# A change to a kernel

A Trainium2 kernel in raw Bass. Each change is traced through the code before it is run; then its result is given, and at the end why.

## The inputs

From the reference program:

~~~python
D_MODEL = 1024
BATCH = 1
SEQ = 1024
DEPTH = 1
DEC_BATCH = 8
DEC_SEQ = 4
PAST_LEN = 4096
PAGE_SIZE = 128
HEAD_DIM = 64
ATT_HEADS = 8
ATT_KV_HEADS = 2
ATT_REP = ATT_HEADS // ATT_KV_HEADS
CMP_BLOCK = 32
CMP_STRIDE = 16
CMP_HIDDEN = 64
SEL_BLOCK = 64
SEL_TOPN = 16
WINDOW = 512
SEL_Q_BLOCK = 64
WIN_Q_BLOCK = 128
N_BUCKETS = 32
MAX_DISTANCE = 128
SSD_HEADS = 8
SSD_HEAD_DIM = 64
SSD_GROUPS = 2
SSD_REP = SSD_HEADS // SSD_GROUPS
SSD_STATE = 64
SSD_CONV = 4
SSD_CHUNK = 128
D_ATT = ATT_HEADS * HEAD_DIM
D_SSD = SSD_HEADS * SSD_HEAD_DIM
D_MIX = D_ATT + D_SSD
D_KV = ATT_KV_HEADS * HEAD_DIM
D_CONV = D_SSD + 2 * SSD_GROUPS * SSD_STATE
D_FF = ((8 * D_MODEL // 3 + 255) // 256) * 256
OFF_KV = D_ATT
OFF_GATE = OFF_KV + 6 * D_KV
OFF_Z = OFF_GATE + 3 * ATT_HEADS
OFF_XBC = OFF_Z + D_SSD
OFF_DT = OFF_XBC + D_CONV
D_IN = OFF_DT + SSD_HEADS
RMS_EPS = 1e-6
SEL_FORCE = 1e30
kernel_name = 'hymba_nsa_ssd_step'
~~~

The reference program's inputs, by name, type and shape:

~~~text
x_prompt: float32 [1, 1024, 1024]
x_sample: float32 [8, 4, 1024]
cache_k_cmp: float32 [1, 320, 128, 2, 64]
cache_v_cmp: float32 [1, 320, 128, 2, 64]
cache_k_sel: float32 [1, 320, 128, 2, 64]
cache_v_sel: float32 [1, 320, 128, 2, 64]
cache_k_win: float32 [1, 8, 512, 2, 64]
cache_v_win: float32 [1, 8, 512, 2, 64]
state_conv: float32 [1, 8, 3, 768]
state_ssm: float32 [1, 8, 8, 64, 64]
page_table: int32 [8, 32]
norm_mix: float32 [1, 1024]
w_in: float32 [1, 1024, 2592]
q_norm: float32 [1, 64]
k_norm: float32 [1, 64]
cmp_pe: float32 [1, 2, 32, 64]
cmp_w1: float32 [1, 2, 32, 64, 64]
cmp_w2: float32 [1, 2, 64, 64]
rel_bias: float32 [32, 8]
conv_w: float32 [1, 4, 768]
conv_b: float32 [1, 768]
dt_bias: float32 [1, 8]
a_log: float32 [1, 8]
d_skip: float32 [1, 8]
ssd_norm: float32 [1, 512]
w_out: float32 [1, 1024, 1024]
norm_ffn: float32 [1, 1024]
w_gate: float32 [1, 1024, 2816]
w_up: float32 [1, 1024, 2816]
w_down: float32 [1, 2816, 1024]
~~~

## The kernel

This version passes the check below. Parts that the changes do not touch are left out, as marked.

~~~python
import math
from collections import deque, namedtuple
from contextlib import ExitStack, contextmanager
import numpy as np
import concourse.bass as bass
from concourse import mybir
from concourse.alu_op_type import AluOpType as ALU
ACT = mybir.ActivationFunctionType
AX = mybir.AxisListType
F32 = mybir.dt.float32
U32 = mybir.dt.uint32
I32 = mybir.dt.int32
P = 128
DM, SEQ, DB, DS, PAST, PAGE = 1024, 1024, 8, 4, 4096, 128
HD, NH, NG, REP = 64, 8, 2, 4
# ... lines 16 to 27 left out
NT = SEQ // P
NS = DB * DS
KT = DM // P
TOK = SEQ + NS
# ... lines 32 to 35 left out
HI, LO = 0, 1
TERMS = ((HI, HI), (HI, LO), (LO, HI))
# ... lines 38 to 60 left out
    at, out = 0, []
# ... lines 62 to 90 left out
def stage(nc, names):
    with ExitStack() as ctx:
        found = {}
        nums = []
        for name in names.split():
            count = 1
            if "*" in name:
                name, count = name.split("*")
            sems = [ctx.enter_context(nc.semaphore(f"{name}_{i}")) for i in range(int(count))]
            nums += [x.num for x in sems]
            found[name] = sems[0] if count == 1 else sems
        yield named(**found)
        with nc.Block() as block:
            @block.sync
            def _(sp):
                nums.sort()
                first = 0
                for i in range(1, len(nums) + 1):
                    if i == len(nums) or nums[i] != nums[i - 1] + 1:
                        sp.sem_clear(range(nums[first], nums[i - 1] + 1))
                        first = i
class Chain:
    def __init__(self, engine, sem):
        self.engine, self.sem, self.n = engine, sem, 0
# ... lines 115 to 119 left out
Q_RAW, Q_UNITS = 2, 4
# ... lines 121 to 124 left out
W_RING, X_RING, EV_RING, RAW_RING = 3, 3, 3, 3
PIECE = TOK // 3
# ... lines 127 to 142 left out
        at = (g * REP + 2 * rp) * BCOPIES * BIASW + 127 - p0
        sp.dma_start(m.table[p0:p0 + BCOPIES, k % 2, :, SEQ - 256:SEQ],
                     bass.AP(m.negbias_dram.tensor, at, [[BIASW - 1, BCOPIES], [BCOPIES * BIASW, 2], [1, 256]])).then_inc(sem, 16)
def stage_project(nc, io, m):
# ... lines 147 to 170 left out
    TA, TB, SUMS, SIDE = m.bank[4], m.bank[5], m.bank[6], m.bank[7]
    PROMPT_END = SEQ - 2 * PIECE
# ... lines 173 to 176 left out
    wp = a("w_in_parts", [P, W_RING, 2, KT, P], F32R)
# ... lines 178 to 204 left out
    N_CMP = SEQ // CSTRIDE
# ... lines 206 to 218 left out
    first = Region(nc, m.qT_start, m.qT_start + 2 * SEQ * 4)
# ... lines 220 to 237 left out
    FIRST_WIN = (SEQ - WIN) // P
# ... lines 239 to 242 left out
    with stage(nc, "x_loaded*3 raw_landed*3 first_landed*3 w_first w_hi w_ready x_root x_scaled x_turned u_whole u_hi u_ready projected taken_a "
# ... lines 244 to 279 left out
        with nc.Block() as block:
# ... lines 281 to 535 left out
                def u_hi(j):
                    for h in range(2):
                        act.wait_ge(s.u_whole, 2 * j + h + 1)
                        nc.scalar.activation(u[:, HI, 4 * h:4 * h + 4, j * P:j * P + rows[j]],
                                             ut_of(j)[:, 4 * h:4 * h + 4, 0:rows[j]], ACT.Copy).then_inc(s.u_hi, 1)
# ... lines 541 to 697 left out
            def _(pool):
                def w_lo(b):
# ... lines 700 to 726 left out
            def _(dve):
# ... lines 728 to 855 left out
                def normed(i):
# ... lines 857 to 861 left out
                    if which >= 6:
# ... lines 863 to 866 left out
                        end = PIECE if p < 2 else PROMPT_END
# ... lines 868 to 959 left out
def stage_ssd(nc, io, m):
# ... lines 961 to 990 left out
    cols = [slice(SEQ, TOK)] + [slice(j * P, (j + 1) * P) for j in range(NT)]
# ... lines 992 to 1297 left out
            def _(sp):
                for kv in range(2):
                    for j in range(2):
                        src = io.cmp_w1[0, kv, 16 * j:16 * (j + 1), :, :].rearrange("(q s) d h -> (s d) q h", s=2)
                        sp.dma_start(w.w1[:, kv, :, j, :], src).then_inc(s.cmp_loaded, 16)
                for b in range(0, DB, 2):
                    sp.wait_ge(s.out_taken, b + 2)
                    for i in range(4):
                        sp.dma_start(hd(io.s_ssm)[:, b:b + 2, i, :], hout[:, b:b + 2, i % 2, i // 2, :]
                                     ).then_inc(m.ssd_stored, 16)
                sp.wait_ge(s.out_taken, DB + 1)
                for i in range(4):
                    sp.dma_start(hd(io.p_ssm)[:, 0, i, :], hout[:, DB, i % 2, i // 2, :]).then_inc(m.ssd_stored, 16)
                sp.wait_ge(s.cmp_loaded, 16 * 4)
# ... lines 1312 to 1314 left out
def stage_prompt_attention(nc, io, m):
# ... lines 1316 to 1373 left out
    with stage(nc, "gates_out gates_in tables q_loaded*2 q_split zeroed table_in*2 scored prepared exp_done rated scaled turned copied_v copied_a weighted o_taken dve_c pool_c") as s:
        def copied(engine, F):
            engine.wait_ge(s.copied_a if by_act[F] else s.copied_v, copies_before[F])
        with nc.Block() as block:
# ... lines 1378 to 1411 left out
            def _(pe):
                def scores(u, i):
# ... lines 1414 to 1425 left out
                    for out, k in parts:
                        for part in (HI, LO):
                            mm = nc.tensor.matmul(out, qs[:, u % Q_UNITS, part, i % 2, :], k, start=part == HI, stop=part == LO)
                    mm.then_inc(s.scored, 1)
                def turn(v, f):
                    t, g, rp = units[v]
                    F = first_fill[v] + f
                    if F >= 3:
                        copied(pe, F - 3)
                    for k, (br, _, col, width) in enumerate(fills(v)[f]):
                        pe.wait_ge(s.scaled, 2 * v + (1 if br == SEL else 2))
                        src = psel if br == SEL else pwc
                        for r in range(2):
                            x = nc.tensor.transpose(m.bank[4 + F % 3][0:width, (2 * k + r) * P:(2 * k + r + 1) * P],
                                                    src[:, v % RING_P, r, col:col + width], c("ident"))
                    x.then_inc(s.turned, 1)
                def weigh(v, f):
                    t, g, rp = units[v]
                    F = first_fill[v] + f
                    copied(pe, F)
                    at = v % O_SLOTS * P
                    for k, (br, kt, col, width) in enumerate(fills(v)[f]):
                        x = (m.vc[0:width, g * HD:(g + 1) * HD] if br == CMP else
                             m.v[:, kt, 0 if br == SEL else 1, g * HD:(g + 1) * HD])
                        for r in range(2):
                            mm = nc.tensor.matmul(m.bank[7][64 * r:64 * r + 64, at:at + P], x, pt_slot(F)[0:width, k, r, :],
# ... lines 1452 to 1466 left out
            def copy(engine, v, f):
                F = first_fill[v] + f
                engine.wait_ge(s.turned, F + 1)
                if F >= SLOTS_P:
                    engine.wait_ge(s.weighted, F - SLOTS_P + 1)
                widths = [x[3] for x in fills(v)[f]]
                dst, src = pt_slot(F), m.bank[4 + F % 3][:, :].rearrange("p (k r q) -> p k r q", k=2, r=2)
                whole = sum(1 for x in widths if x == P)
                parts = [(dst[:, 0:whole, :, :], src[:, 0:whole, :, :])] if whole else []
                if whole < len(widths):
                    parts.append((dst[0:widths[-1], whole, :, :], src[0:widths[-1], whole, :, :]))
                for to, have in parts:
                    x = nc.scalar.activation(to, have, ACT.Copy) if by_act[F] else nc.vector.tensor_copy(to, have)
                x.then_inc(s.copied_a if by_act[F] else s.copied_v, 1)
            def region(n, keys):
                return m.psum[:, 1024 * (n % 2):1024 * (n % 2) + keys]
# ... lines 1483 to 1606 left out
def sample_order():
# ... lines 1608 to 1611 left out
    weights = lambda hb: [("weights", hb, i) for i in range(10)]
# ... lines 1613 to 1628 left out
        _, u, sh, h = chunk
# ... lines 1630 to 1636 left out
def sample_attention(nc, io, m, w):
    c = m.c
    order, chunks = sample_order(), sample_chunks()
    at = {fill: f for f, fill in enumerate(order)}
# ... lines 1641 to 1657 left out
    with stage(nc, "zeroed q_placed turned copied_v copied_a used grouped w2_in win_k_in win_v_in shifted added hidden_done projected "
# ... lines 1659 to 1661 left out
        def copied(engine, f):
# ... lines 1663 to 1670 left out
        with nc.Block() as block:
# ... lines 1672 to 1704 left out
            def _(pool):
                nc.gpsimd.memset(w.w2[:, :, :], 0.0)
                nc.gpsimd.memset(w.hid[:, 255:256], 0.0)
                nc.gpsimd.memset(w.pc[:, 255:256], 0.0)
                nc.gpsimd.memset(w.imp[:, 0:257:256], 0.0)
                nc.gpsimd.memset(w.score[:, SCORES - 1:SCORES], 2e30)
                nc.gpsimd.memset(w.q[:, :, :, :], 0.0).then_inc(s.zeroed, 1)
                for n, chunk in list(enumerate(chunks))[EARLY:]:
                    if n >= RING:
                        kind, hb, h, sh = chunks[n - RING][:4]
                        if kind == "comp":
                            pool.wait_ge(s.grouped, 4 * hb + 2 * h + sh + 1)
                        elif kind == "keys":
                            pool.wait_ge(s.turned, at["keys", hb, 4 * h + 2 * sh + 1, chunks[n - RING][4]] + 1)
                        else:
                            used(pool, "weights", hb, 4 * h + 2 * sh + 1)
                    gather(nc, io, m, n, chunk)
            @block.tensor
            def _(pe):
                def turn(f):
# ... lines 1725 to 1759 left out
                def compress(f, u, q):
# ... lines 1761 to 1768 left out
                    mm = nc.tensor.matmul(m.bank[u % 2][:, :], m.cmp.w1[:, u % 2, q, :, :].rearrange("p j h -> p (j h)"),
                                          w.fill[:, f % SLOTS, :], start=(q == 0), stop=(q == 7))
                    mm.then_inc(s.used, 1)
                def project(u):
# ... lines 1773 to 1778 left out
                    for h in range(2):
                        mm = nc.tensor.matmul(m.bank[2][:, h * P:(h + 1) * P], w.hid[:, h * P:(h + 1) * P], w.w2[:, u % 2, :],
                                              start=True, stop=True)
                    mm.then_inc(s.projected, 1)
                def score_compressed(f, hb):
# ... lines 1784 to 1788 left out
                    for b in range(B4):
                        mm = nc.tensor.matmul(m.bank[6][32 * b:32 * b + 32, 0:255], w.q[:, hb, b, :],
                                              w.kcT[:, b * 256:b * 256 + 255], start=True, stop=True)
                    mm.then_inc(s.used, 2)
                    for br, keys in enumerate((m.ksTs, m.kwTs)):
                        for b in range(B4):
                            t0 = (hb * B4 + b) * DS
                            mm = nc.tensor.matmul(m.bank[6][32 * b:32 * b + 32, 256 + DS * br:256 + DS * (br + 1)],
# ... lines 1797 to 1802 left out
                def score(f, hb, j):
# ... lines 1804 to 1811 left out
                    for b in range(B4):
                        mm = nc.tensor.matmul(m.bank[(j + 1) % 2][32 * b:32 * b + 32, :], w.q[:, hb, b, :],
                                              w.fill[:, (f - 3 + b) % SLOTS, :], start=True, stop=True)
                    mm.then_inc(s.used, 4)
                def score_window(f, hb):
# ... lines 1817 to 1819 left out
                    for b in range(B4):
                        mm = nc.tensor.matmul(m.bank[1][32 * b:32 * b + 32, :], w.q[:, hb, b, :],
# ... lines 1822 to 1831 left out
                def weigh(f, hb, i):
# ... lines 1833 to 1842 left out
                    for k in range(4):
# ... lines 1844 to 1846 left out
                        for b in range(B4):
                            mm = nc.tensor.matmul(m.bank[bank][32 * b:32 * b + 32, col:col + P],
# ... lines 1849 to 1870 left out
            def copy(engine, f):
                kind, hb, i = order[f][:3]
                engine.wait_ge(s.turned, f + 1)
                if f >= SLOTS:
                    engine.wait_ge(s.used, f - SLOTS + 1)
                bank = m.bank[3 + f % 3]
                dst = w.kcT[:, 512 * i:512 * (i + 1)] if kind == "kc" else w.fill[:, f % SLOTS, :]
                parts = [(dst, bank[:, :])]
                if kind == "weights" and i == 9:
                    parts = [(dst[:, 0:256], bank[:, 0:256]), (dst[0:DS, 256:512], bank[0:DS, 256:512])]
                for to, src in parts:
                    if ACT_FILLS[f]:
                        x = nc.scalar.activation(to, src, ACT.Copy)
                    else:
                        x = nc.vector.tensor_copy(to, src)
                x.then_inc(s.copied_a if ACT_FILLS[f] else s.copied_v, 1)
# ... lines 1887 to 2145 left out
def stage_sample_attention(nc, io, m):
# ... lines 2147 to 2166 left out
    w.top = sb("top", [P, 16])
# ... lines 2168 to 2173 left out
    w.sum = sb("row_sums_s", [P, 2, 7])
    w.rs = sb("row_scale_s", [P, 2, 3])
    sample_attention(nc, io, m, w)
def stage_finish_mixer(nc, io, m):
    c = m.c
    size = KT // 2 * QUARTER * 4
# ... lines 2180 to 2186 stand in the diff
    mT = low("mixT", [P, 2, 2, KT, P], F32R)
    x = low("x_again", [P, 3, DM])
    ss = nc.alloc_sbuf_tensor_at("ss2", [P, 6], F32, offset=low.at)
    xp = io.x_prompt.rearrange("o (n p) c -> p (o n) c", p=P)
    hp = io.h_dram[0:SEQ, :].rearrange("(n p) c -> p n c", p=P)
    n = NT + 1
# ... lines 2193 to 2195 left out
    with stage(nc, "o_loaded x_loaded*3 w_hi w_split w_split_pool turned mT_hi mT_ready mixed h_ready h_stored h_normed "
                   "h_turned u_whole u_sum u_hi u_split h_root h_rstd act_c h_early") as s:
        with nc.Block() as block:
            @block.sync
            def _(sp):
                def store(j):
                    sp.wait_ge(s.h_ready, 2 * j + 2)
# ... lines 2203 to 2227 left out
            def _(act):
                chain = Chain(act, s.act_c)
                def mix_hi(j, halves=range(2)):
                    for h in halves:
                        if j == NT or h == 1:
                            act.wait_ge(s.turned, j + h if j < NT else j + h + 1)
                        if j >= 2:
                            act.wait_ge(s.mixed, 2 * (j - 1))
                        nc.scalar.activation(mT[:, j % 2, HI, 4 * h:4 * h + 4, 0:rows[j]], mixed_T(j, h),
                                             ACT.Copy).then_inc(s.mT_hi, 1)
                def statistics(j):
                    r = rows[j]
                    act.wait_ge(s.h_ready, 2 * j + 2)
# ... lines 2241 to 2243 left out
                for k in range(KT):
# ... lines 2245 to 2248 left out
                    nc.scalar.activation(wo[:, HI, k, :], raw[:, k, :], ACT.Copy, scale=gain).then_inc(s.w_hi, 1)
                for j in range(n + 1):
                    if j + 1 < n:
                        mix_hi(j + 1)
                    if j >= 1:
                        i = j - 1
                        statistics(i)
                        for p in {5: range(7)}.get(i, ()):
# ... lines 2257 to 2262 stand in the diff
                    for k in range(first, KT):
                        i = nc.tensor.transpose(m.bank[banks[k // 4]][:, (k % 4) * P:(k % 4) * P + r],
                                                src[:, k * P:(k + 1) * P], c("ident")[0:r, 0:r])
                        if k % 4 == 3:
                            i.then_inc(sem, 1)
                def w_out_split(k):
# ... lines 2269 to 2271 left out
                    else:
                        pe.wait_ge(s.w_split, k + 1 - by_pool)
# ... lines 2274 to 2279 left out
                def turn_h(j):
                    pe.wait_ge(s.h_normed, j + 1)
                    if j >= 1:
                        pe.wait_ge(s.u_whole, 2 * j)
                    turn(x[0:rows[j], j % 3, :], rows[j], (4, 5), s.h_turned)
                turn_mix(0)
                for j in range(n):
# ... lines 2287 to 2289 left out
                    if j >= 2:
                        pe.wait_ge(s.h_ready, 2 * (j - 1))
                    for h in range(2):
                        for k in range(KT):
# ... lines 2294 to 2296 left out
                                w_out_split(k)
                            for a, b in TERMS:
                                mm = nc.tensor.matmul(m.bank[2 * (j % 2) + h][0:r, :], mT[:, j % 2, a, k, 0:r],
                                                      wo[:, b, k, h * 512:(h + 1) * 512],
                                                      start=(k == 0 and (a, b) == TERMS[0]),
                                                      stop=(k == KT - 1 and (a, b) == TERMS[-1]))
# ... lines 2303 to 2315 stand in the diff
                    for h in halves:
                        dve.wait_ge(s.mT_hi, 2 * j + h + 1)
                        nc.vector.tensor_tensor(mT[:, j % 2, LO, 4 * h:4 * h + 4, 0:rows[j]], mixed_T(j, h),
                                                mT[:, j % 2, HI, 4 * h:4 * h + 4, 0:rows[j]].bitcast(F32),
                                                ALU.subtract).then_inc(s.mT_ready, 1)
                for k in range(KT):
# ... lines 2322 to 2325 left out
                    dve.wait_ge(s.w_hi, k + 1)
# ... lines 2327 to 2331 left out
                    x_.then_inc(s.w_split, 1)
                for j in range(n + 1):
                    if j + 1 < n:
                        mix_lo(j + 1)
                    if j >= 1:
# ... lines 2337 to 2339 left out
                        for h in range(2):
                            dve.wait_ge(s.mixed, 2 * i + h + 1)
                            part = m.mix[0:r, i, h * 512:(h + 1) * 512]
                            nc.vector.tensor_tensor(part, m.bank[2 * (i % 2) + h][0:r, :],
                                                    x[0:r, i % 3, h * 512:(h + 1) * 512], ALU.add).then_inc(s.h_ready, 1)
                        dve.wait_ge(s.h_root, i + 1)
                        nc.vector.reciprocal(ss[0:r, 4 + i % 2:5 + i % 2], ss[0:r, 2 + i % 2:3 + i % 2]).then_inc(s.h_rstd, 1)
# ... lines 2347 to 2352 stand in the diff
                                dve.wait_ge(s.h_early, 32)
                            for q in range(i * P // QUARTER, (i * P + r - 1) // QUARTER + 1):
                                t0, t1 = max(i * P, q * QUARTER), min(i * P + r, (q + 1) * QUARTER)
                                x_part = nc.vector.tensor_tensor(
                                    m.u_whole[q // 2, U_WHOLE[h, q % 2]][:, :, t0 - q * QUARTER:t1 - q * QUARTER],
                                    four(m.bank[4 + h], r)[:, :, t0 - i * P:t1 - i * P],
                                    m.gffn[:, 4 * h:4 * h + 4].unsqueeze(2).broadcast_to([P, 4, t1 - t0]), ALU.mult)
                            x_part.then_inc(s.u_whole, 1)
                        if i == 4:
                            dve.wait_ge(s.u_whole, 2 * i + 2)
                        for k in {4: range(5)}.get(i, ()):
                            p, a, b, op = U_SUMS[k]
                            if k >= 3:
# ... lines 2366 to 2371 stand in the diff
                            nc.vector.tensor_tensor(lo[:, :, :], m.u_whole[0, PRODUCTS[p]][:, :, :], m.u[0, PRODUCTS[p], HI][:, :, :].bitcast(F32),
                                                    ALU.subtract).then_inc(s.u_split, 1)
FT = DFF // P
QUARTER = TOK // 4
PRODUCTS = (1, 3, 5, 4, 2, 6, 7)
U_WHOLE = {(0, 0): 2, (0, 1): 6, (1, 0): 7, (1, 1): 5}
# ... lines 2378 to 2386 stand in the diff
D_STEPS = len(DOWN) * PAIRS
D_SLOTS, D_EARLY = 8, 4
D_W = {1: ((0, 0), (1, 1), ALU.add), 2: ((0, 0),), 3: ((0, 1), (1, 1), ALU.subtract), 4: ((1, 0), (0, 0), ALU.subtract), 5: ((1, 1),),
       6: ((0, 0), (0, 1), ALU.add), 7: ((1, 0), (1, 1), ALU.add)}
# ... lines 2391 to 2397 stand in the diff
SUMS_BEFORE = [sum(len(pieces) == 3 for _, pieces in W_TILES[:w]) for w in range(len(W_TILES) + 1)]
DRAINED = [sum(len(D_INTO[DOWN[k // 4]]) for k in range(tile + 1)) for tile in range(4 * len(DOWN))]
def g_block(i, p):
    return (i - 1) * PAIRS + p
def place_token_sums(nc, m, u0, u1_low, u1, u1_last):
    kh = KT // 2
    size = kh * QUARTER * 4
    m.u, m.u_whole = {}, {}
# ... lines 2406 to 2409 left out
    for k, i in enumerate(range(1, 8)):
        for part in (HI, LO):
            put(0, i, part, u0 + (2 * k + part) * size)
    for k, i in enumerate((2, 5, 6)):
        put(1, i, LO, u1_low + k * size)
    rest = [(i, part) for i in range(1, 8) for part in (HI, LO) if not (part == LO and i in (2, 5, 6, 7))]
    for k, (i, part) in enumerate(rest):
        put(1, i, part, u1 + k * size)
# ... lines 2418 to 2436 stand in the diff
    e = mid("silu_gate", [P, 2, 2, 2 * QUARTER])
    s5, s2 = mid("five", [P, QUARTER]), mid("two", [P, QUARTER])
    c12, c21 = low("c_12", [P, QUARTER]), low("c_21", [P, QUARTER])
    pairs = PAIRS
    last = pairs - 1
# ... lines 2442 to 2448 stand in the diff
        f, k = f_k
        return raw[side][:, kh * k:kh * k + kh, f * P:(f + 1) * P]
    def whole_w(side, p):
        return w_whole[side, p][:, :, :]
    def at(t, mul, add):
        reg, off = t
        v = off * mul + add
        return v if reg is None else reg * mul + v
    def over_pairs(engine, turn):
        turn((None, 0), True)
# ... lines 2459 to 2465 stand in the diff
        with nc.Block() as block:
            @block.sync
            def _(sp):
                def load(t, side):
                    sp.dma_start(raw[side][:, :, :], sides[side][:, :, t, :].rearrange("p c o q -> p (c o) q")
                                 ).then_inc(s.landed[side], 16)
# ... lines 2472 to 2479 left out
                def store_first(t):
                    sp.wait_ge(s.g_ready, at(t, 8, 8))
                    to_block(t, 3, e[:, 0, 0, 0:NC]).then_inc(s.plain_stored, 16)
                    store_rest(t, 0).then_inc(s.plain_stored, 16)
                def store_second(t):
                    sp.wait_ge(s.g_ready, at(t, 8, 12))
# ... lines 2486 to 2495 left out
                def turn(t, more):
                    if more:
                        following = slice(t[1] + 1, t[1] + 2) if t[0] is None else bass.ds(t[0] + t[1] + 1, 1)
                        sp.wait_ge(s.w_split, at(t, 14, 7))
                        load(following, 0)
                        sp.wait_ge(s.w_split, at(t, 14, 14))
                        load(following, 1)
                    store_first(t)
                    if not more:
                        sp.wait_ge(s.m_done, 28 * pairs - 7)
                        sp.wait_ge(s.plain_stored, 32 * last)
                        down_first_loads(sp, s, d)
                        sp.wait_ge(s.m_done, 28 * pairs)
                        down_second_loads(sp, s, d)
                    store_second(t)
# ... lines 2511 to 2514 left out
            def _(act):
                def hi(t, side, p):
                    i = PRODUCTS[p]
                    if i in W_PLAIN:
                        if side == 0 and opening(t):
                            act.wait_ge(m.gate_in, 16)
                        if not opening(t):
                            act.wait_ge(s.landed[side], at(t, 16, 16 * side))
                            act.wait_ge(s.m_done, at(t, 28, 14 * side - 21 + p + 1))
                        elif side == 1:
                            act.wait_ge(s.landed[side], 16)
                        src = piece(side, W_PLAIN[i])
                    else:
                        act.wait_ge(s.w_sum, at(t, 10, 5 * side + [q for q in PRODUCTS if q in W_SUMS].index(i) + 1))
                        src = whole_w(side, p)
                    nc.scalar.activation(wp[side, p][:, HI, :, :], src, ACT.Copy).then_inc(s.w_hi, 1)
                def copy(t, side, tg, i):
                    n = 3 if i == 5 else 5
                    act.wait_ge(s.m_done, at(t, 28, 14 * side + 7 * tg + n))
                    act.wait_ge(s.c_done, at(t, 32, 16 * side + 8 * tg + (10 if i == 5 else 12)))
                    nc.scalar.activation((s5 if i == 5 else s2)[:, :], bank(tg, i), ACT.Copy).then_inc(s.copied, 1)
                def silu(t, tg):
                    act.wait_ge(s.c_done, at(t, 32, 16 + 8 * tg + 8))
# ... lines 2538 to 2556 stand in the diff
                    hi(t, 1, 1)
                    copy(t, 0, 1, 2)
                    for p in range(2, 4):
                        hi(t, 1, p)
                    silu(t, 0)
# ... lines 2562 to 2564 left out
                def turn(t, more):
                    for side in range(2):
                        if side == 0 and opening(t):
                            first_gate(t)
                            continue
                        for tg in range(2):
                            early, late = ((0, 1), (2, 3)) if tg == 0 else ((4,), (5, 6))
                            for ps, i in ((early, 5), (late, 2)):
                                if side == 0 or more:
                                    for p in ps:
                                        hi(t if side == 0 else (t[0], t[1] + 1), 1 - side, p)
                                copy(t, side, tg, i)
                                if side == 1 and tg == 1 and not more:
                                    step = 0 if i == 5 else 1
                                    down_w_hi(nc, act, s, d, step)
# ... lines 2580 to 2586 stand in the diff
            @block.tensor
            def _(pe):
                def turn(t):
# ... lines 2590 to 2616 stand in the diff
                    a, b, op = W_SUMS[PRODUCTS[p]]
                    if side == 0 and opening(t):
                        dve.wait_ge(m.gate_in, 16)
                    else:
                        dve.wait_ge(s.landed[side], at(t, 16, 16 * side))
                    if not opening(t):
                        dve.wait_ge(s.m_done, at(t, 28, 14 * side - 21 + p + 1))
                    nc.vector.tensor_tensor(whole_w(side, p), piece(side, a), piece(side, b), op).then_inc(s.w_sum, 1)
                def w_lo(t, side, p):
                    i = PRODUCTS[p]
                    dve.wait_ge(s.w_hi, at(t, 14, 7 * side + p + 1))
                    src = piece(side, W_PLAIN[i]) if i in W_PLAIN else whole_w(side, p)
                    nc.vector.tensor_tensor(wp[side, p][:, LO, :, :], src, wp[side, p][:, HI, :, :].bitcast(F32),
                                            ALU.subtract).then_inc(s.w_split, 1)
                def weights(t, side):
# ... lines 2632 to 2641 stand in the diff
                    dve.wait_ge(s.u_hi, p + 1)
                    nc.vector.tensor_tensor(m.u[1, i, LO][:, :, :], m.u_whole[1, i][:, :, :],
                                            m.u[1, i, HI][:, :, :].bitcast(F32), ALU.subtract).then_inc(s.u_split, 1)
                def one_set(t, side, tg, work):
                    base = lambda n: at(t, 32, 16 + 16 * side + 8 * tg + n)
                    multiplied = lambda n: dve.wait_ge(s.m_done, at(t, 28, 14 * side + 7 * tg + n))
                    done = lambda n: dve.wait_ge(s.c_done, base(n))
                    scaled = lambda n: dve.wait_ge(s.g_ready, at(t, 8, 4 * tg + 4 + n))
# ... lines 2650 to 2652 left out
                    def combine(out, x, y, op):
                        nc.vector.tensor_tensor(out, x, y, op).then_inc(s.c_done, 1)
                    def times(n, i, j, x):
                        g = e[:, tg, i, j * QUARTER:(j + 1) * QUARTER]
                        done(n)
                        nc.vector.tensor_tensor(g, g, x, ALU.mult).then_inc(s.g_ready, 1)
                    part = lambda i, j: e[:, tg, i, j * QUARTER:(j + 1) * QUARTER]
                    gate = side == 0
                    copied = lambda n: dve.wait_ge(s.copied, at(t, 8, 4 * side + 2 * tg + n))
# ... lines 2662 to 2666 left out
                    dve.wait_ge(s.g_ready, at(t, 8, 4) if gate else at(t, 8, 4 * tg + 4))
# ... lines 2668 to 2679 left out
                    if not gate:
                        dve.wait_ge(s.silu_done, at(t, 2, tg + 1))
# ... lines 2682 to 2694 left out
                def token_sums(t):
                    a11, a12, a21, a22 = [e[:, tg, i, 0:NC] for tg in range(2) for i in range(2)]
                    dve.wait_ge(s.g_ready, at(t, 8, 12))
                    nc.vector.tensor_tensor(cross_sum[:, :], a11, a22, ALU.add).then_inc(s.t_sum, 1)
                    nc.vector.tensor_tensor(odd_sum[:, :], a21, a11, ALU.subtract).then_inc(s.t_sum, 1)
# ... lines 2700 to 2703 left out
                    nc.vector.tensor_tensor(a12, a12, a22, ALU.subtract).then_inc(s.t_sum, 1)
                    nc.vector.tensor_tensor(a21, a21, a22, ALU.add).then_inc(s.t_sum, 1)
                def turn(t, more):
                    for side in range(2):
                        w = []
                        if side == 0 or more:
# ... lines 2710 to 2718 stand in the diff
                        if side == 1 and not more:
                            plans[1][1] = [lambda j=j: down_w_sum(nc, dve, s, d, j) for j in range(2)]
                            plans[1][2], plans[1][3] = [[lambda f=f, j=j: f(nc, dve, s, d, j) for f in (down_w_lo, down_g_lo)]
                                                        for j in range(2)]
                        for tg in range(2):
# ... lines 2724 to 2731 stand in the diff
    early, late = Region(nc, m.base_end, early_end), Region(nc, early_end, m.end)
    g_x, g_lo, g_hi, w_x, w_lo, w_hi = [], [], [], [], [], []
    for k in range(D_SLOTS):
        region = early if k < D_EARLY else late
        for name, x, lo, hi in (("g", g_x, g_lo, g_hi), ("w", w_x, w_lo, w_hi)):
            x.append(nc.alloc_sbuf_tensor_at(f"{name}d_whole_{k}", [P, NC], F32, offset=region.at))
# ... lines 2738 to 2768 left out
def down_sync(sp, s, d):
# ... lines 2770 to 2786 left out
    def store(a, c, q):
        r, cols = 2 * QUARTER * a + P * q, slice(c * NC, (c + 1) * NC)
# ... lines 2789 to 2850 left out
def down_tensor(nc, pe, s, d):
    pe.wait_ge(s.c_done, 16 + 32 * PAIRS - 5)
    pe.wait_ge(s.copied, 8 * PAIRS)
    for j in range(D_STEPS):
# ... lines 2855 to 2862 left out
        for q in range(4):
# ... lines 2864 to 2866 left out
            for a, b in TERMS:
                mm = nc.tensor.matmul(d.bank[D_BANKS[tile % len(D_BANKS)]][:, :], g[a][:, q * P:(q + 1) * P], w[b][:, :],
# ... lines 2869 to 2871 left out
        for k, (r, c) in enumerate(D_REST.get(DOWN[n], ())):
            pe.wait_ge(s.wd_lo, w0 + k + 1)
            whi, wlo = d.w_hi[(w0 + k) % D_SLOTS], d.w_lo[(w0 + k) % D_SLOTS]
            first, final = p == 0 and k == 0, p == PAIRS - 1 and k == 1
            both = [(2 * NS, whi), (NS, wlo)]
            for rows, part in both if first else both[::-1]:
                mm = nc.tensor.matmul(d.bank[D_REST_BANKS[c]][0:rows, :], d.rest[:, 2 * p + r, 0:rows], part[:, :],
# ... lines 2879 to 2940 left out
class Region:
    def __init__(self, nc, start, end):
        self.nc, self.at, self.end = nc, start, end
    def __call__(self, name, shape, dtype=F32):
        size = int(np.prod(shape[1:])) * (2 if dtype == mybir.dt.bfloat16 else 4)
        t = self.nc.alloc_sbuf_tensor_at(name, list(shape), dtype, offset=self.at)
        self.at += -(-size // 32) * 32
        assert self.at <= self.end, (name, self.at, self.end)
        return t
class Memory:
    def __init__(self, nc):
        self.psum = nc.alloc_psum_tensor("banks", [P, 8 * 512], F32)
        self.bank = [self.psum[:, i * 512:(i + 1) * 512] for i in range(8)]
        start, end = -(-nc.sbuf_base // 32) * 32, nc.sbuf_usable_end // 32 * 32
# ... lines 2955 to 2998 left out
        self.end = end
        self.mix_start = end - (NT + 1) * DM * 4
# ... lines 3001 to 3003 left out
        self.hin = self.mix[:, 0:DB, DATT:DATT + 4 * HD].rearrange("p b (i g d) -> p b i g d", i=2, g=NG)
    def c(self, name):
        a, b = CONST_COLS[name]
        return self.consts[:, a:b]
def program(nc, io):
# ... lines 3009 to 3014 stand in the diff
            several = lambda name, n: [ctx.enter_context(nc.semaphore(f"{name}_{i}")) for i in range(n)]
            m.ring_landed = several("ring_landed", RING)
            m.w_out_in = several("w_out_in", KT)
            for f in STAGES:
                f(nc, io, m)
# ... lines 3020 to 3054 left out
~~~

## The check

Each version is built for the chip and then run in the instruction-level simulator with its race detector on. The run must end, and the outputs must be finite and agree with the reference within bounds. A version can fail by a data race, a semaphore race, a deadlock, NaN or inf, wrong values, a read of memory that it has not written, or a refusal by the build. The simulator fills memory that was never written with NaN and refuses most reads of bytes that still belong to an earlier tile.

## Change 1, to the kernel above

~~~diff
--- before.py
+++ after.py
@@ -2180,7 +2180,12 @@
     place_token_sums(nc, m, m.base_end, m.base_end + 14 * size, m.base_end + 17 * size, m.mix_start)
     m.u1_end = m.base_end + 27 * size
     m.gate_raw = nc.alloc_sbuf_tensor_at("w_gate_raw", [P, KT, 2 * P], F32, offset=m.mix_start + size)
-    m.gate_raw_end = m.mix_start + size + KT * 2 * P * 4
+    first = Region(nc, m.mix_start + size + KT * 2 * P * 4, m.end)
+    m.first_whole, m.first_wp = {}, {}
+    for p in range(len(FIRST)):
+        m.first_whole[p] = nc.alloc_sbuf_tensor_at(f"w_whole_first_{p}", [P, KT // 2, P], F32, offset=first.at + KT // 2 * P * 4)
+        m.first_wp[p] = first(f"w_sum_first_{p}", [P, 2, KT // 2, P], F32R)
+    m.first_end = first.at
     low = Region(nc, m.base_end + 17 * size, m.mix_start)
     raw = m.w_out_raw
     wo = low("w_out", [P, 2, KT, DM], F32R)
@@ -2257,6 +2262,9 @@
                             act.wait_ge(s.u_sum, 5)
                             x_hi = m.u[0, PRODUCTS[p], HI]
                             nc.scalar.activation(x_hi[:, :, :], m.u_whole[0, PRODUCTS[p]][:, :, :], ACT.Copy).then_inc(s.u_hi, 1)
+                        for p in {NT - 2: range(len(FIRST))}.get(i, ()):
+                            act.wait_ge(m.first_sum, sum(q in W_SUMS for q in FIRST[:p + 1]))
+                            nc.scalar.activation(m.first_wp[p][:, HI, :, :], first_weights(m, p), ACT.Copy).then_inc(m.first_hi, 1)
             @block.tensor
             def _(pe):
                 def turn(src, r, banks, sem, first=0):
@@ -2303,13 +2311,32 @@
                         mm.then_inc(s.mixed, 1)
                     if j >= 1:
                         turn_h(j - 1)
+                pe.wait_ge(s.h_ready, 2 * NT)
+                for p, i in enumerate(FIRST):
+                    pe.wait_ge(m.first_split, p + 1)
+                    pe.wait_ge(s.u_split, p + 1)
+                    for k in range(KT // 2):
+                        for a, b in TERMS:
+                            mm = nc.tensor.matmul(m.bank[FIRST_BANKS[i]][:, 0:QUARTER], m.first_wp[p][:, a, k, :], m.u[0, i, b][:, k, :],
+                                                  start=(k == 0 and (a, b) == TERMS[0]), stop=(k == KT // 2 - 1 and (a, b) == TERMS[-1]))
+                    mm.then_inc(m.first_done, 1)
                 turn_h(n - 1)
             @block.gpsimd
             def _(pool):
+                def early_sum(i, cols):
+                    _, a, b, op = next(u for u in U_SUMS if u[0] == i)
+                    nc.gpsimd.tensor_tensor(m.u_whole[1, i][:, :, cols], m.u_whole[1, a][:, :, cols], m.u_whole[1, b][:, :, cols],
+                                            op).then_inc(m.early_sum, 1)
                 for k in SPLIT_BY_POOL:
                     pool.wait_ge(s.w_hi, k + 1)
                     nc.gpsimd.tensor_tensor(wo[:, LO, k, :], raw[:, k, :], wo[:, HI, k, :].bitcast(F32),
                                             ALU.subtract).then_inc(s.w_split_pool, 1)
+                pool.wait_ge(s.u_whole, 2 * (NT - 1))
+                pool.wait_ge(s.mixed, 2 * n)
+                early_sum(EARLY_SUMS[0], slice(0, QUARTER))
+                pool.wait_ge(s.u_whole, 2 * NT)
+                for i in EARLY_SUMS[1:]:
+                    early_sum(i, slice(0, EARLY_COLS))
             @block.vector
             def _(dve):
                 def mix_lo(j, halves=range(2)):
@@ -2347,6 +2374,10 @@
                         dve.wait_ge(s.h_rstd, i + 1)
                         nc.vector.tensor_scalar(x[0:r, i % 3, :], m.mix[0:r, i, :], ss[0:r, 4 + i % 2:5 + i % 2], None,
                                                 ALU.mult).then_inc(s.h_normed, 1)
+                        for p in {NT - 1: range(len(FIRST))}.get(i, ()):
+                            dve.wait_ge(m.first_hi, p + 1)
+                            nc.vector.tensor_tensor(m.first_wp[p][:, LO, :, :], first_weights(m, p),
+                                                    m.first_wp[p][:, HI, :, :].bitcast(F32), ALU.subtract).then_inc(m.first_split, 1)
                         for h in range(2):
                             dve.wait_ge(s.h_turned, 2 * i + h + 1)
                             if h == 1 and i == 4:
@@ -2366,6 +2397,12 @@
                                 dve.wait_ge(s.u_sum, k)
                             nc.vector.tensor_tensor(m.u_whole[0, p][:, :, :], m.u_whole[0, a][:, :, :], m.u_whole[0, b][:, :, :],
                                                     op).then_inc(s.u_sum, 1)
+                        for p in {NT - 2: range(len(FIRST))}.get(i, ()):
+                            dve.wait_ge(m.gate_in, 16)
+                            if FIRST[p] in W_SUMS:
+                                a, b, op = W_SUMS[FIRST[p]]
+                                nc.vector.tensor_tensor(m.first_whole[p][:, :, :], gate_piece(m, a), gate_piece(m, b), op
+                                                        ).then_inc(m.first_sum, 1)
                         for p in {5: range(3), 6: range(3, 7)}.get(i, ()):
                             dve.wait_ge(s.u_hi, p + 1)
                             lo = m.u[0, PRODUCTS[p], LO]
@@ -2378,9 +2415,10 @@
 U_SUMS = ((1, 2, 5, ALU.add), (3, 6, 5, ALU.subtract), (4, 7, 2, ALU.subtract), (6, 2, 6, ALU.add), (7, 7, 5, ALU.add))
 W_SUMS = {1: ((0, 0), (1, 1), ALU.add), 5: ((0, 0), (0, 1), ALU.add), 2: ((1, 0), (1, 1), ALU.add),
           6: ((1, 0), (0, 0), ALU.subtract), 7: ((0, 1), (1, 1), ALU.subtract)}
-SUM_AT = {i: k + 1 for k, (i, _, _, _) in enumerate(U_SUMS)}
 W_PLAIN = {3: (0, 0), 4: (1, 1)}
-POOL_SUMS = 3
+FIRST, FIRST_BANKS = PRODUCTS[:3], {1: 6, 3: 7, 5: 2}
+EARLY_SUMS, EARLY_COLS = (4, 1, 3), NT * P - 3 * QUARTER
+LATE_SUM_AT = {i: k + 1 for k, i in enumerate((1, 3, 6, 7))}
 NC = DM // 2
 PAIRS = FT // 2
 DOWN = (3, 5, 2, 4, 1, 6, 7)
@@ -2391,7 +2429,7 @@
 D_REST = {5: ((1, 1), (0, 1)), 2: ((0, 0), (1, 0))}
 D_INTO = {1: ((0, 0, ALU.add), (1, 1, ALU.add)), 2: ((1, 0, ALU.add), (1, 1, ALU.subtract)), 3: ((0, 1, ALU.add), (1, 1, ALU.add)),
           4: ((0, 0, ALU.add), (1, 0, ALU.add)), 5: ((0, 0, ALU.subtract), (0, 1, ALU.add)), 6: ((1, 1, ALU.add),), 7: ((0, 0, ALU.add),)}
-D_BANKS, D_REST_BANKS = (6, 0, 7, 1, 3, 2), (4, 5)
+D_BANKS, D_REST_BANKS = (0, 6, 1, 7, 3, 2), (4, 5)
 W_TILES = [(j, D_W[DOWN[j // PAIRS]] if k == 0 else D_REST[DOWN[j // PAIRS]][1:])
            for j in range(D_STEPS) for k in range(2 if DOWN[j // PAIRS] in D_REST else 1)]
 W_OF_STEP = [[w for w, (j, _) in enumerate(W_TILES) if j == step] for step in range(D_STEPS)]
@@ -2418,19 +2456,27 @@
     put(1, 7, LO, u1_last)
 def opening(t):
     return t[0] is None and t[1] == 0
+def gate_piece(m, f_k):
+    f, k = f_k
+    return m.gate_raw[:, KT // 2 * k:KT // 2 * (k + 1), f * P:(f + 1) * P]
+def first_weights(m, p):
+    i = FIRST[p]
+    return gate_piece(m, W_PLAIN[i]) if i in W_PLAIN else m.first_whole[p][:, :, :]
 def stage_ffn(nc, io, m):
     sides = [io.w_gate.rearrange("o (c p) (f q) -> p (o c) f q", p=P, q=2 * P),
              io.w_up.rearrange("o (c p) (f q) -> p (o c) f q", p=P, q=2 * P)]
     kh = KT // 2
     mid = Region(nc, m.u1_end, m.mix_start)
-    top = Region(nc, m.gate_raw_end, m.end)
+    top = Region(nc, m.first_end, m.end)
     up_raw = top("w_up_raw", [P, KT, 2 * P])
     raw = [m.gate_raw, up_raw]
     wp, w_whole = {}, {}
     for n in range(14):
-        region = mid if n < 11 else top
-        w_whole[n // 7, n % 7] = nc.alloc_sbuf_tensor_at(f"w_whole_{n}", [P, kh, P], F32, offset=region.at + kh * P * 4)
-        wp[n // 7, n % 7] = region(f"w_sum_{n}", [P, 2, kh, P], F32R)
+        if n < len(FIRST):
+            w_whole[0, n], wp[0, n] = m.first_whole[n], m.first_wp[n]
+            continue
+        w_whole[n // 7, n % 7] = nc.alloc_sbuf_tensor_at(f"w_whole_{n}", [P, kh, P], F32, offset=mid.at + kh * P * 4)
+        wp[n // 7, n % 7] = mid(f"w_sum_{n}", [P, 2, kh, P], F32R)
     low = Region(nc, m.base_start, m.base_end)
     d_low, c_low = low.at, low.at + 2 * QUARTER * 4
     d1, d2 = low("one_less_five", [P, QUARTER]), low("one_less_two", [P, QUARTER])
@@ -2442,7 +2488,7 @@
     odd_sum = top("s_6", [P, NC])
     cross_sum = nc.alloc_sbuf_tensor_at("s_1", [P, NC], F32, offset=c_low)
     d = place_down(nc, m, m.base_end + 14 * kh * QUARTER * 4, d_low, io)
-    banks = ({1: 0, 3: 1, 5: 2, 4: 3, 2: 4, 6: 5, 7: 6}, {1: 7, 3: 2, 5: 0, 4: 3, 2: 1, 6: 4, 7: 5})
+    banks = (FIRST_BANKS | {4: 3, 2: 4, 6: 5, 7: 0}, {1: 1, 3: 2, 5: 6, 4: 3, 2: 7, 6: 4, 7: 5})
     needs = ({1: 10, 3: 11, 5: 14, 4: 13, 2: 15, 6: 16, 7: 8}, {1: 3, 3: 10, 5: 11, 4: 13, 2: 14, 6: 11, 7: 15})
     bank = lambda tg, i: m.bank[banks[tg][i]][:, 0:QUARTER]
     def piece(side, f_k):
@@ -2459,7 +2505,7 @@
         with engine.Fori(0, pairs - 2) as t:
             turn((t, 1), True)
         turn((None, last), False)
-    with stage(nc, "landed*2 w_sum w_hi w_split u_sum u_sum_pool u_hi u_split m_done copied c_done silu_done g_ready "
+    with stage(nc, "landed*2 w_sum w_hi w_split u_sum u_hi u_split m_done copied c_done silu_done g_ready "
                    "t_sum plain_stored s5_stored first_stored second_stored "
                    f"g_in*{D_SLOTS} right_in*{PAIRS} left_in*{PAIRS} rest_in rest_h_in h_in wd_sum wd_hi wd_lo gd_hi gd_lo "
                    "used tile_done drained rest_hi rest_split rest_low rest_sum rest_y y_stored") as s:
@@ -2538,19 +2584,14 @@
                     nc.scalar.activation(e[:, tg, :, :], e[:, tg, :, :], ACT.Silu).then_inc(s.silu_done, 1)
                 def u_hi(p):
                     i = PRODUCTS[p]
-                    if i in SUM_AT and SUM_AT[i] <= POOL_SUMS:
-                        act.wait_ge(s.u_sum_pool, SUM_AT[i])
-                    elif i in SUM_AT:
-                        act.wait_ge(s.u_sum, SUM_AT[i] - POOL_SUMS)
+                    if i in LATE_SUM_AT:
+                        act.wait_ge(s.u_sum, LATE_SUM_AT[i])
                     nc.scalar.activation(m.u[1, i, HI][:, :, :], m.u_whole[1, i][:, :, :], ACT.Copy).then_inc(s.u_hi, 1)
                 def first_gate(t):
                     u_hi(0)
                     u_hi(1)
-                    copy(t, 0, 0, 5)
-                    u_hi(2)
-                    u_hi(3)
                     copy(t, 0, 0, 2)
-                    for p in range(4, 7):
+                    for p in range(2, 7):
                         u_hi(p)
                     copy(t, 0, 1, 5)
                     hi(t, 1, 0)
@@ -2580,7 +2621,10 @@
                                     down_g_hi(nc, act, s, d, step)
                             if side == 0:
                                 silu(t, tg)
-                for p in range(7):
+                act.wait_ge(m.early_sum, len(EARLY_SUMS))
+                hi((None, 0), 0, 3)
+                copy((None, 0), 0, 0, 5)
+                for p in range(4, 7):
                     hi((None, 0), 0, p)
                 over_pairs(act, turn)
                 down_scalar(nc, act, s, d)
@@ -2590,27 +2634,24 @@
                     for side in range(2):
                         for tg in range(2):
                             for p, i in enumerate(PRODUCTS):
+                                if opening(t) and side == 0 and tg == 0 and i in FIRST:
+                                    continue
                                 if tg == 0:
-                                    pe.wait_ge(s.w_split, t * 14 + 7 * side + p + 1)
+                                    pe.wait_ge(s.w_split, at(t, 14, 7 * side + p + 1))
                                 elif side == 0:
                                     pe.wait_ge(s.u_split, p + 1)
-                                pe.wait_ge(s.c_done, t * 32 + 16 * side + 8 * tg + needs[tg][i])
+                                pe.wait_ge(s.c_done, at(t, 32, 16 * side + 8 * tg + needs[tg][i]))
                                 for k in range(kh):
                                     for a, b in TERMS:
                                         mm = nc.tensor.matmul(bank(tg, i), wp[side, p][:, a, k, :], m.u[tg, i, b][:, k, :],
                                                               start=(k == 0 and (a, b) == TERMS[0]),
                                                               stop=(k == kh - 1 and (a, b) == TERMS[-1]))
                                 mm.then_inc(s.m_done, 1)
-                with pe.Fori(0, last) as t:
-                    turn(t)
-                turn(last)
+                turn((None, 0))
+                with pe.Fori(0, last - 1) as t:
+                    turn((t, 1))
+                turn((None, last))
                 down_tensor(nc, pe, s, d)
-            @block.gpsimd
-            def _(pool):
-                for k in range(POOL_SUMS):
-                    i, a, b, op = U_SUMS[k]
-                    nc.gpsimd.tensor_tensor(m.u_whole[1, i][:, :, :], m.u_whole[1, a][:, :, :], m.u_whole[1, b][:, :, :],
-                                            op).then_inc(s.u_sum_pool, 1)
             @block.vector
             def _(dve):
                 def w_sum(t, side, p):
@@ -2632,10 +2673,12 @@
                     return [lambda f=f, p=p: f(t, side, p) for f, p in
                             ((w_sum, 0), (w_sum, 2), (w_lo, 0), (w_lo, 1), (w_sum, 4), (w_lo, 2), (w_lo, 3),
                              (w_sum, 5), (w_sum, 6), (w_lo, 4), (w_lo, 5), (w_lo, 6))]
-                def u_sum(k):
-                    i, a, b, op = U_SUMS[k]
-                    dve.wait_ge(s.u_sum_pool, k - 1)
-                    nc.vector.tensor_tensor(m.u_whole[1, i][:, :, :], m.u_whole[1, a][:, :, :], m.u_whole[1, b][:, :, :],
+                def u_sum(i):
+                    _, a, b, op = next(u for u in U_SUMS if u[0] == i)
+                    cols = slice(EARLY_COLS, QUARTER) if i in EARLY_SUMS else slice(0, QUARTER)
+                    if i == 6:
+                        dve.wait_ge(s.u_sum, LATE_SUM_AT[3])
+                    nc.vector.tensor_tensor(m.u_whole[1, i][:, :, cols], m.u_whole[1, a][:, :, cols], m.u_whole[1, b][:, :, cols],
                                             op).then_inc(s.u_sum, 1)
                 def u_lo(p):
                     i = PRODUCTS[p]
@@ -2710,9 +2753,9 @@
                             w = weights(t if side == 0 else (t[0], t[1] + 1), 1 - side)
                         plans = [w[:4], w[4:5], w[5:6], w[6:7], []], [w[7:9], w[9:10], w[10:11], w[11:], []]
                         if side == 0 and opening(t):
-                            us = [lambda k=k: u_sum(k) for k in range(POOL_SUMS, 5)]
+                            us = [lambda i=i: u_sum(i) for i in LATE_SUM_AT]
                             ul = [lambda p=p: u_lo(p) for p in range(7)]
-                            plans = ([ul[:1], [us[0], ul[1]], [us[1], ul[2]], ul[3:4], ul[4:5]],
+                            plans = ([first[:2], first[2:] + us[:2] + ul[:1], [ul[1], us[2], us[3], ul[2]], ul[3:4], ul[4:5]],
                                      [ul[5:], w[:4], w[4:7], w[7:9], w[9:]])
                         if side == 1 and more:
                             plans[1][4].append(lambda: token_sums(t))
@@ -2724,8 +2767,12 @@
                             one_set(t, side, tg, plans[tg])
                 nc.vector.memset(d1[:, 0:1], 0.0).then_inc(s.c_done, 16)
                 nc.vector.memset(d2[:, 0:1], 0.0).then_inc(s.g_ready, 4)
-                for f in weights((None, 0), 0):
-                    f()
+                dve.wait_ge(m.first_done, len(FIRST))
+                dve.wait_ge(m.early_sum, len(EARLY_SUMS))
+                for k, (sem, count) in enumerate(((s.w_sum, 2), (s.w_hi, len(FIRST)), (s.w_split, len(FIRST)), (s.m_done, len(FIRST)))):
+                    nc.vector.memset(c12[:, k:k + 1], 0.0).then_inc(sem, count)
+                first = [lambda f=f, p=p: f((None, 0), 0, p) for f, p in
+                         ((w_sum, 4), (w_lo, 3), (w_sum, 5), (w_sum, 6), (w_lo, 4), (w_lo, 5), (w_lo, 6))]
                 over_pairs(dve, turn)
                 down_vector(nc, dve, s, d, lambda: token_sums((None, last)))
 def place_down(nc, m, early_end, low_at, io):
@@ -3009,6 +3056,9 @@
     m = Memory(nc)
     with (nc.semaphore("bias_in") as m.bias_in,
           nc.semaphore("params_in") as m.params_in, nc.semaphore("gate_in") as m.gate_in,
+          nc.semaphore("first_sum") as m.first_sum, nc.semaphore("first_hi") as m.first_hi,
+          nc.semaphore("first_split") as m.first_split, nc.semaphore("first_done") as m.first_done,
+          nc.semaphore("early_sum") as m.early_sum,
           nc.semaphore("q_first") as m.q_first, nc.semaphore("o_stored") as m.o_stored, nc.semaphore("ssm_loaded") as m.ssm_loaded,
           nc.semaphore("ssd_stored") as m.ssd_stored):
         with ExitStack() as ctx:
~~~

### Trace

1. The hunks, in order.
 - Mixer allocation: `first_whole` and `first_wp` for three products, placed after `gate_raw` inside the mix area.
 - Mixer ACT: HI parts at i = 6, on `first_hi`.
 - Mixer PE: three products into banks 6, 7, 2, on `first_done`.
 - Mixer Pool: sums 4, 1, 3 of the second half, on `early_sum`.
 - Mixer DVE: LO parts at i = 7 (`first_split`) and weight sums at i = 6 (`first_sum`).
 - Constants: `FIRST`, `EARLY_COLS`, `LATE_SUM_AT`, and a new `D_BANKS` order.
 - FFN stage: buffers 0 to 2 reused, banks renamed, the Pool block and `u_sum_pool` removed, ACT, PE and DVE openings rewritten, four memsets that raise `w_sum`, `w_hi`, `w_split`, `m_done`.
 - Program: five semaphores.

2. Constants. TOK = 1056, QUARTER = 264, NT = 8, n = 9, KT // 2 = 4. `size` = 4·264·4 = 4224 bytes. `EARLY_COLS` = 1024 − 792 = 232. DFF = 2816, so FT = 22 and PAIRS = 11. `FIRST` = (1, 3, 5).

3. Space. `mid` held 11 pairs of 4096 bytes and still holds n = 3..13, which is 11. `top` loses three pairs and starts 12288 bytes higher. The totals are unchanged.

4. Bank renaming. The old maps under 0→6, 1→7, 6→0, 7→1 give exactly the new maps: tg 0 {1:6, 3:7, 5:2, 4:3, 2:4, 6:5, 7:0} and tg 1 {1:1, 3:2, 5:6, 4:3, 2:7, 6:4, 7:5}. `D_BANKS` (6,0,7,1,3,2) becomes (0,6,1,7,3,2) under the same map. `needs` therefore still describes the same reuse.

5. Can the early products collide in bank 2? Mixer row j uses banks 2·(j%2)+h, so j = 7 last wrote banks 2 and 3. `pe.wait_ge(s.h_ready, 2 * NT)` needs 16, raised after DVE's i = 7 reads. Row 8 uses banks 0 and 1, and `turn_h` uses 4 and 5. The banks of `turn_mix` are in lines left out; its row 8 readers must finish before the row 8 products if those wait for `mT_ready`. Nothing printed contradicts this.

6. Pool's early sums. Sum 4 = 7 − 2 covers tokens 528..791, within rows up to 6; `u_whole` ≥ 14 covers rows 0..6. Sums 1 and 3 read 5 at tokens 792..1023, and `u_whole` ≥ 16 covers row 7. DVE's row 8 then writes columns 232..263 only. With ten slots of `rest` from base_end + 17·size, the outputs lie in the bytes of `wo` (65536 long); `mixed` ≥ 18 means PE has finished with it. All three operands are SBUF, legal for Pool. Late sums 1 and 3 fill columns 232..263. Sum 6 waits `u_sum` ≥ 2 before overwriting 6, which sum 3 reads. Sum 7 follows the `early_sum` ≥ 3 wait. This closes.

7. Mixer progress. DVE at i = 6 raises `first_sum` to 2 (products 1 and 5; 3 is plain). ACT's waits are 1, 1, 2. DVE at i = 7 waits `first_hi` 1..3. PE waits `first_split` 1..3 and `u_split` 1..3, the latter raised at i = 5. The only outside dependency is `gate_in` at i = 6.

8. Which bytes do the new weights occupy? Relative to `mix_start`, `gate_raw` runs 4224..12416. The three `first_wp` are 12416..16512, 16512..20608 and 20608..24704. A row of `m.mix` is DM·4 = 4096 bytes, so rows 3, 4, 5 and the first 128 bytes of row 6 (24576..24704) are covered. `first_whole[2]` is 22656..24704: row 5 and the head of row 6.

9. Who still reads those rows? `m.mix[0:r, i, ...]` is the h row that DVE makes at `h_ready`, normalises into `x`, and that `store(j)`, after `sp.wait_ge(s.h_ready, 2 * j + 2)`, sends to `h_dram`. DVE's own reads and ACT's `statistics(6)` are over before the new write, since DVE has waited for `h_root` and for `h_turned`, which PE raises after its wait for `h_normed`. The store DMA is another matter.

10. Is `store(6)` ordered before the i = 6 write of `first_whole[2]`? DVE's printed waits by then include `h_early` ≥ 32, `h_turned`, `u_sum`, and the new `gate_in` ≥ 16. `h_early` ≥ 32 is two increments of 16, taken at i = 4 before `u_whole[1, 7]`, which covers row 0 and 128 bytes of row 1. It cannot speak for row 6, whose h does not exist yet. `h_turned` and `h_normed` come from compute engines, and neither engine has a printed wait for the store of row 6 before it raises them for i = 6, so they say nothing of that DMA's reads. The Trainium skill's DMA page has only the full completion count mean that a transfer is done; issue alone does not.

11. Does `gate_in` supply it? The gate load is in lines left out. Its destination, 4224..12416, covers rows 1, 2 and 128 bytes of row 3, so it needs the stores of rows 1 to 3 only. Being unchanged, it has no need of rows 4, 5 or 6. If it is queued after store 3, the stores of rows 4, 5 and 6 are all unordered with the writes at i = 6. If it waits for every store, it needs `h_ready` = 18, which DVE raises at i = 8, and DVE would be held at i = 6 for ever. Only a load placed just past the store of row 6 is safe, and no printed line shows one.

12. Two of ACT's writes in the same iteration, `first_wp[1][HI]` at 16512..18560 (row 4) and `first_wp[2][HI]` at 20608..22656 (row 5), inherit only that same `gate_in` through `first_sum`. No wait on `h_stored` was added anywhere.

13. FFN openings. The memsets follow `first_done` ≥ 3. `m_done` then gets 3 from DVE before PE's fourth product, which needs `w_split` ≥ 4 from a later DVE instruction, so those are ordered. `w_hi` differs: ACT's `hi((None, 0), 0, 3)` waits only `early_sum` and `gate_in`, so its +1 is unordered with DVE's +3. `w_lo(3)` waits for 4, which needs both, yet either may arrive last. ACT's next increment needs `w_sum` ≥ 3, after the memsets. The value is sound; a strict semaphore check might object, but later than the mixer.

14. FFN loops. PE now runs (None, 0), then (t, 1) for t = 0..9−1, then (None, 10): pairs 0, 1..9, 10. The waits on the removed Pool block's `u_sum_pool` are all gone. `first` is defined before `over_pairs` calls `turn`. The opening plan runs `w_sum` 4 before ACT's `hi` 4 needs `w_sum` 3. The inner slot order of `one_set` is left out and nothing printed opposes it.

15. Weighing. The arithmetic, banks and sums hold. The earliest weak place is the reuse of mix rows 3..6 while the h stores may still be reading, above all `first_whole[2]` over row 5 and the head of row 6 at i = 6. Only an unseen placement of the gate load could order it. Second is a hang if that load waits for all stores, third the shared `w_hi`. The forecast is a data race between an h store and the early weight writes.

Verdict before the run: it fails with a data race (chance of passing: 33 in 100).

### Result

The version passed the check. It also gave the right result on a Trainium2 chip.

## Why change 1 passed

A near version failed with a data race:

~~~text
RaceCondition: Single-core race (core 0)
READ(u_whole_1_7_13509) without proper synchronization with prior op WRITE(u_whole_1_7_13509) which is DVE instruction #1435, but this READ is only synchronized with DVE instructions through #1432.
Prior Instruction I-14503 : DVE TensorTensor wait:S[h_turned_0]>=14 out=[dt.float32@u_whole_1_7_13509_set+240:[[1056, 128], [264, 4], [1, 24]]] in=[dt.float32@banks_set+2560:[[4096, 128], [128, 4], [1, 24]], dt.float32@gffn_50_set+4:[[8, 128], [1, 4], [0, 24]]] op=AluOpType.mult 
[cut]
~~~

From that version to this one:

~~~diff
--- before.py
+++ after.py
@@ -2332,4 +2332,5 @@
                     nc.gpsimd.tensor_tensor(wo[:, LO, k, :], raw[:, k, :], wo[:, HI, k, :].bitcast(F32),
                                             ALU.subtract).then_inc(s.w_split_pool, 1)
+                pool.wait_ge(s.u_whole, 2 * (NT - 1))
                 pool.wait_ge(s.mixed, 2 * n)
                 early_sum(EARLY_SUMS[0], slice(0, QUARTER))
@@ -2769,6 +2770,6 @@
                 dve.wait_ge(m.first_done, len(FIRST))
                 dve.wait_ge(m.early_sum, len(EARLY_SUMS))
-                for sem, count in ((s.w_sum, 2), (s.w_hi, len(FIRST)), (s.w_split, len(FIRST)), (s.m_done, len(FIRST))):
-                    nc.vector.memset(c12[:, 0:1], 0.0).then_inc(sem, count)
+                for k, (sem, count) in enumerate(((s.w_sum, 2), (s.w_hi, len(FIRST)), (s.w_split, len(FIRST)), (s.m_done, len(FIRST)))):
+                    nc.vector.memset(c12[:, k:k + 1], 0.0).then_inc(sem, count)
                 first = [lambda f=f, p=p: f((None, 0), 0, p) for f, p in
                          ((w_sum, 4), (w_lo, 3), (w_sum, 5), (w_sum, 6), (w_lo, 4), (w_lo, 5), (w_lo, 6))]
~~~

The easiest place to break was Pool's first early sum, `early_sum(EARLY_SUMS[0], slice(0, QUARTER))`, which reads all 264 columns of products 7 and 2 of the second half. Product 7 is finished by DVE at row i = 6, half h = 1: tokens 768 to 791, columns 240 to 263.

`pool.wait_ge(s.mixed, 2 * n)` does not cover that write. PE's last `mixed` increment follows `turn_h(6)`, which waits for `h_normed` 7 and `u_whole` 12. That proves DVE's row 6 normalisation, not the `u_whole` writes after it.

Of the two waits just before sum 4, the near version had only this one. Its message names the write with `wait:S[h_turned_0]>=14`, offset 240 and 24 columns, DVE #1435, with synchronisation only through #1432. From the code, #1432 is likely the row 6 normalisation; the two h = 0 parts and the first h = 1 part then make #1435. The reader, whose text is cut, is likely Pool's sum 4.

`pool.wait_ge(s.u_whole, 2 * (NT - 1))` requires 14, which row 6 raises only after its last part. The deciding rule is from the code and message: a semaphore orders only what precedes its increment. The same edit gave each memset its own column of `c12`; that change alone is not run.

The trace in hindsight. The false step is 15, with the verdict; what steps 10 to 12 say of the printed lines holds. Step 11 says "no printed line shows one" and step 15 turns that into a data race. The stores and the gate load stand in lines left out, so the printed code could neither convict nor clear them; step 11 itself granted that a load placed after row 6's store is safe. It was assumed that no such order existed. The passing run reported no such race; which line gives the order is not shown.

The bytes in step 8 recount correctly. Step 6 reached the deciding line, "`u_whole` ≥ 14 covers rows 0..6", but did not ask whether `mixed` ≥ 18 would have been enough; the PE order `mixed`, then `turn_h(j - 1)`, shows it would not.

Step 13's suspicion, the two unordered increments of `w_hi`, stands in the passing version and is no fault there: `w_lo(3)` waits for 4, which needs both the +3 and the +1.

To carry over. When a sum is moved to another engine and started early, trace each operand's last partial write to the semaphore raised after it, and check that a wait kept for freeing the output's bytes is not taken as proof that the inputs are complete. An order that only unseen lines could give is not evidence of a race.
